# A change to a kernel

A Trainium2 kernel in Tile for eight cores. Each change is traced through the code before it is run; then its result is given, and at the end why.

## The inputs

From the reference program:

~~~python
D_MODEL = 1024
BATCH = 1
SEQ = 2048
DEPTH = 1
N_META = 16
D_SSM = D_MODEL // 2
D_POOL = D_MODEL - D_SSM
SSM_GROUP = 16
SSM_GROUPS = D_SSM // SSM_GROUP
SSM_STATE = 64
POOL_WINDOWS = (2, 4, 8, 16)
POOL_GROUPS = len(POOL_WINDOWS)
POOL_GROUP_DIM = D_POOL // POOL_GROUPS
D_FF = ((8 * D_MODEL // 3 + 255) // 256) * 256
STEP_MIN = 1e-3
STEP_MAX = 1e-1
EPS = 1e-6
kernel_name = "hymba_s5_multiscale_pool_hybrid"
_first_inputs = setup_float32
_narrow_inputs = setup_float32
~~~

The reference program's inputs, by name, type and shape, before any split over the cores:

~~~text
x: bfloat16 [1, 2048, 1024]
meta_tokens: bfloat16 [16, 1024]
norm1_g: bfloat16 [1, 1024]
w_in: bfloat16 [1, 1024, 1024]
ssm_lambda_re: bfloat16 [1, 32, 64]
ssm_lambda_im: bfloat16 [1, 32, 64]
ssm_log_step: bfloat16 [1, 32]
ssm_b_re: bfloat16 [1, 32, 64, 16]
ssm_b_im: bfloat16 [1, 32, 64, 16]
ssm_c_re: bfloat16 [1, 32, 16, 64]
ssm_c_im: bfloat16 [1, 32, 16, 64]
ssm_d: bfloat16 [1, 32, 16]
ssm_glu_w: bfloat16 [1, 32, 16, 16]
ssm_glu_b: bfloat16 [1, 32, 16]
ssm_norm_g: bfloat16 [1, 512]
pool_w: bfloat16 [1, 4, 128, 128]
pool_scale: bfloat16 [1, 4, 128]
pool_norm_g: bfloat16 [1, 512]
w_out: bfloat16 [1, 1024, 1024]
norm2_g: bfloat16 [1, 1024]
w_gate: bfloat16 [1, 1024, 2816]
w_up: bfloat16 [1, 1024, 2816]
w_down: bfloat16 [1, 2816, 1024]
final_norm_g: bfloat16 [1024]
~~~

## The kernel

This version passes the check below.

~~~python
import math
from contextlib import ExitStack
import ml_dtypes
import numpy as np
from concourse import bass, mybir
BF = mybir.dt.bfloat16
F32 = mybir.dt.float32
ACT = mybir.ActivationFunctionType
OP = mybir.AluOpType
GROUPS = [list(range(8))]
EIGHT = ("core_a", "core_b", "hbm")
D = 1024
FF = 2816
NF = FF // 128
EPS = 1e-6
WINDOWS = (2, 4, 8, 16)
TWO_PI = 6.2831850
MAGIC = 12582912.0
GELU_A = 0.7978845608028654
GELU_B = 0.044715
NC = 258
NP = 9 + NC
IN_FLIGHT = 3
SYNC = mybir.DependencyInfo(mybir.DependencyClass.Sync, mybir.DependencyReason.DATA)
def input_shard_spec():
    return {
        "ssm_lambda_re": (None, EIGHT, None),
        "ssm_lambda_im": (None, EIGHT, None),
        "ssm_log_step": (None, EIGHT),
        "ssm_b_re": (None, EIGHT, None, None),
        "ssm_b_im": (None, EIGHT, None, None),
        "ssm_c_re": (None, EIGHT, None, None),
        "ssm_c_im": (None, EIGHT, None, None),
        "ssm_d": (None, EIGHT, None),
        "ssm_glu_w": (None, EIGHT, None, None),
        "ssm_glu_b": (None, EIGHT, None),
    }
def _band_tables():
    rows = np.arange(128)
    main = np.zeros((128, 4, 128), np.float32)
    halo = np.zeros((2, 48, 2, 4, 128), np.float32)
    lag = rows[None, :] - rows[:, None]
    hlag = rows[None, :] - (np.arange(16) - 16)[:, None]
    for k, w in enumerate(WINDOWS):
        main[:, k, :] = ((lag >= 0) & (lag < w)) / w - (lag == 0)
        m = ((hlag >= 0) & (hlag < w)) / w
        halo[0, 32:48, 0, k, :] = m
        halo[1, 0:16, 0, k, :] = m
        halo[:, 16:32, 1, k, :] = m
    return main.astype(ml_dtypes.bfloat16), halo.astype(ml_dtypes.bfloat16)
def kernel(tc, ins, outs):
    with ExitStack() as top:
        _body(tc, tc.nc, ins, outs[0], top)
def _body(tc, nc, ins, out, top):
    V, S, G, T = nc.vector, nc.scalar, nc.gpsimd, nc.tensor
    E = mybir.EngineType
    top.enter_context(tc.manual_schedule(engines={E.PE, E.DVE, E.Activation}))
    pid = nc.sync.partition_id()
    main_np, halo_np = _band_tables()
    band_d = nc.inline_tensor(main_np, name="band_main")
    bandh_d = nc.inline_tensor(halo_np, name="band_halo")
    ident_d = nc.inline_tensor(np.eye(128).astype(ml_dtypes.bfloat16), name="ident_c")
    blk = np.zeros((128, 8), np.float32)
    blk[np.arange(128), np.arange(128) // 16] = 1.0
    blk_d = nc.inline_tensor(blk.astype(ml_dtypes.bfloat16), name="blk_c")
    ramp = np.zeros((128, NP), np.float32)
    ramp[:, :9] = np.arange(9)
    ramp[:, 9:] = np.arange(NC)
    ramp_d = nc.inline_tensor(ramp, name="ramp_c")
    a = top.enter_context(tc.sbuf_pool(name="sb", bufs=1))
    psum = top.enter_context(tc.psum_pool(name="psum", bufs=1))
    def bank(name, tag, dtype=F32, shape=(512,)):
        return psum.tile([128, *shape], dtype, name=name, tag=tag, bufs={"c": 3, "m": 2, "f": 3}[tag])
    def tile(name, shape, dtype=BF, tag=None, bufs=1):
        return a.tile(list(shape), dtype, name=name, tag=tag or name, bufs=bufs)
    x = ins["x"]
    xb = tile("xb", [128, 2, D])
    def load_x(t):
        nc.sync.dma_start(out=xb[:, t, :], in_=x[0, bass.ds(pid * 128 + 1024 * t, 128), :])
    nhalf = tile("nhalf", [128, 4], F32)
    dummy = tile("dummy", [128, 1], F32)
    V.memset(nhalf[:], -0.5)
    quarter = tile("quarter", [128, 2], F32)
    V.memset(quarter[:, 0:1], 0.25)
    V.memset(quarter[:, 1:2], 0.0)
    phalf = tile("phalf", [128, 1], F32)
    V.memset(phalf[:], 0.5)
    S.activation(out=dummy[:], in_=nhalf[:, 0:1], func=ACT.Exp)
    load_x(0)
    ident = tile("ident", [128, 128])
    nc.sync.dma_start(out=ident[:], in_=ident_d[:, :])
    lam = tile("lam", [128, 2, 2])
    lst = tile("lst", [128, 2])
    nc.scalar.dma_start(out=lam[:, 0, :], in_=ins["ssm_lambda_re"][0].rearrange("(j g) p -> (g p) j", g=2))
    nc.scalar.dma_start(out=lam[:, 1, :], in_=ins["ssm_lambda_im"][0].rearrange("(j g) p -> (g p) j", g=2))
    ls = ins["ssm_log_step"][0].rearrange("(j g) -> g j", g=2)
    for gl in range(2):
        nc.scalar.dma_start(out=lst[gl * 64 : gl * 64 + 64, :], in_=ls[gl].partition_broadcast(64))
    g1 = tile("g1", [128, 8])
    G.dma_start(out=g1[:], in_=ins["norm1_g"][0].rearrange("(k p) -> p k", p=128))
    bb = tile("bb", [128, 2, 2, 16])
    cn = tile("cn", [64, 2, 2, 64])
    ramp_t = tile("ramp_t", [128, NP], F32)
    G.dma_start(out=ramp_t[:], in_=ramp_d[:, :])
    G.dma_start(out=bb[:, 0], in_=ins["ssm_b_re"][0].rearrange("(j g) p h -> (g p) j h", g=2))
    G.dma_start(out=bb[:, 1], in_=ins["ssm_b_im"][0].rearrange("(j g) p h -> (g p) j h", g=2))
    for ri, nm in enumerate(("ssm_c_re", "ssm_c_im")):
        cv = ins[nm][0].rearrange("g h p -> (g h) p")
        G.dma_start(out=cn[:, ri], in_=cv.unsqueeze(1).to_broadcast([64, 2, 64]))
    winl = [tile(f"winl{i}", [128, 4, 512], tag=f"S1{i}") for i in range(2)]
    w_in = ins["w_in"][0].rearrange("(k p) n -> p k n", p=128)
    for i in range(2):
        nc.sync.dma_start(out=winl[i][:], in_=w_in[:, 4 * i : 4 * i + 4, 0:512])
    load_x(1)
    xhm = tile("xhm", [48, D], tag="ypT")
    xblk = x[0].rearrange("(b r) d -> b r d", r=16)
    nc.sync.dma_start(out=xhm[0:16, :], in_=xblk[bass.ds((pid * 8 + 127) % 128, 1)].rearrange("o r d -> (o r) d"))
    nc.sync.dma_start(out=xhm[16:32, :], in_=xblk[bass.ds(pid * 8 + 63, 1)].rearrange("o r d -> (o r) d"))
    nc.sync.dma_start(out=xhm[32:48, :], in_=ins["meta_tokens"][:, :])
    wown = tile("wown", [128, 8, 64])
    nc.sync.dma_start(out=wown[:], in_=w_in[:, :, bass.ds(pid * 64, 64)])
    winv = tile("winv", [128, 8, 512], tag="S3")
    for i in range(2):
        nc.sync.dma_start(out=winv[:, 4 * i : 4 * i + 4, :], in_=w_in[:, 4 * i : 4 * i + 4, 512:1024])
    d2 = tile("d2", [128, 1])
    gb = tile("gb", [128, 1])
    gw = tile("gw", [128, 16])
    for par in range(2):
        sl = slice(par * 64, par * 64 + 64)
        nc.sync.dma_start(out=d2[sl, :], in_=ins["ssm_d"][0].rearrange("g (h o) -> (g h) o", o=1))
        nc.sync.dma_start(out=gb[sl, :], in_=ins["ssm_glu_b"][0].rearrange("g (h o) -> (g h) o", o=1))
        nc.sync.dma_start(out=gw[sl, :], in_=ins["ssm_glu_w"][0].rearrange("g h k -> (g h) k"))
    blk_t = tile("blk_t", [128, 8])
    nc.sync.dma_start(out=blk_t[:], in_=blk_d[:, :])
    band = tile("band", [128, 4, 128])
    bandh = tile("bandh", [48, 2, 4, 128])
    nc.sync.dma_start(out=band[:], in_=band_d[:, :, :])
    notfirst = (pid + 7) // 8
    nc.sync.dma_start(out=bandh[:], in_=bandh_d[bass.ds(notfirst, 1)].rearrange("o p t w n -> (o p) t w n"))
    pw = tile("pw", [128, 4, 128])
    nc.sync.dma_start(out=pw[:], in_=ins["pool_w"][0].rearrange("g c d -> c g d"))
    psc = tile("psc", [128, 4])
    nc.sync.dma_start(out=psc[:], in_=ins["pool_scale"][0].rearrange("g d -> d g"))
    gs = tile("gs", [128, 4])
    gp = tile("gp", [128, 4])
    nc.sync.dma_start(out=gp[:], in_=ins["pool_norm_g"][0].rearrange("(k p) -> p k", p=128))
    sg_view = ins["ssm_norm_g"][0].rearrange("(r m c) -> r c m", r=8, m=4)
    w_out = ins["w_out"][0]
    wop = tile("wop", [128, 4, D], tag="S5")
    nc.sync.dma_start(out=wop[:], in_=w_out[512:1024, :].rearrange("(k p) n -> p k n", p=128))
    wos = tile("wos", [128, 4, D], tag="S6")
    wsr = w_out[0:512, :].rearrange("(r m c) n -> r c m n", r=8, m=4)
    for r in range(8):
        nc.sync.dma_start(out=gs[r * 16 : r * 16 + 16, :], in_=sg_view[r])
    for r in range(8):
        nc.sync.dma_start(out=wos[r * 16 : r * 16 + 16], in_=wsr[r])
    g2 = tile("g2", [128, 8])
    nc.sync.dma_start(out=g2[:], in_=ins["norm2_g"][0].rearrange("(k p) -> p k", p=128))
    gfin = tile("gfin", [128, D])
    nc.sync.dma_start(out=gfin[:], in_=ins["final_norm_g"][:].partition_broadcast(128))
    sent = []
    def paced(out_ap, in_ap):
        i = nc.sync.dma_start(out=out_ap, in_=in_ap)
        if len(sent) >= IN_FLIGHT:
            tc.add_manual_dep(i.ins, sent[-IN_FLIGHT], SYNC, reason="pace")
        sent.append(i.ins.name)
    wview = [ins[n][0].rearrange("(k p) n -> p k n", p=128) for n in ("w_gate", "w_up")]
    wgu = []
    starts = (0, 256, 768, 1280, 1792)
    for i, c0 in enumerate(starts):
        wdt = 256 if i == 0 else 512
        wt = tile(f"wgu{i}", [128, 2, 8, wdt])
        wgu.append([(lambda k, co, wt=wt, gu=gu: wt[:, gu, k, co : co + 128]) for gu in range(2)])
        for s0 in range(0, wdt, 256):
            for gu in range(2):
                for kh in range(2):
                    ks = slice(4 * kh, 4 * kh + 4)
                    paced(wt[:, gu, ks, s0 : s0 + 256], wview[gu][:, ks, c0 + s0 : c0 + s0 + 256])
    ones = tile("ones", [128, 1])
    V.memset(ones[:], 1.0)
    X1 = tile("X1", [128, 2, 2, 8, 64], tag="Q")
    V.memset(X1[:], 0.0)
    X2 = tile("X2", [128, 2, 2, 10, 64])
    Bk = tile("Bk", [128, 2, 2, 64])
    V.memset(X2[:], 0.0)
    V.memset(Bk[:], 0.0)
    stat = tile("stat", [128, 64], F32)
    nstat = [0]
    def scol(n=1):
        nstat[0] += n
        return stat[:, nstat[0] - n : nstat[0]]
    def rstd_of(sumsq, n, parts=128, div=1.0):
        w = sumsq.shape[1]
        tmp, dst = scol(w), scol(w)
        V.tensor_scalar(out=tmp[:parts], in0=sumsq, scalar1=1.0 / (n * div), scalar2=EPS, op0=OP.mult, op1=OP.add)
        G.tensor_tensor(out=dst[:parts], in0=tmp[:parts], in1=nhalf[:parts, :w], op=OP.pow)
        return dst
    n1T, u2, yT, n2T, St, py, pBs, gts, zss, uTs = ([None, None] for _ in range(10))
    winu = tile("winu", [128, 8, 4, 128], tag="S2")
    g1f = tile("g1f", [128, 8], F32)
    def sumsq_in(src, parts):
        junk = tile("junk", [128, D])
        sq = scol()
        S.activation(out=junk[:parts, :], in_=src, func=ACT.Square, accum_out=sq[:parts])
        return sq
    def scale_in(src, parts, sq):
        r = rstd_of(sq[:parts], D, parts)
        xn = tile("xn", [128, D], tag="xn", bufs=2)
        V.tensor_scalar(out=xn[:parts, :], in0=src, scalar1=r[:parts], scalar2=None, op0=OP.mult)
        return xn
    def transpose_in(xn, parts, dst, tag):
        pt = bank("pt", tag, BF, (8, 128))
        for k in range(8):
            T.transpose(pt[:, k, :parts], xn[:parts, k * 128 : k * 128 + 128], ident[:parts, :parts])
        S.copy(out=dst[:, 0:4], in_=pt[:, 0:4, :parts])
        V.tensor_copy(out=dst[:, 4:8], in_=pt[:, 4:8, :parts])
    def scale_winu(ks, eng):
        for k in ks:
            o = winu[:, k].rearrange("p m (s y) -> p s m y", s=8)
            i = winl[k // 4][:, k % 4, :].rearrange("p (s m y) -> p s m y", s=8, m=4)
            if eng is V:
                V.tensor_scalar(out=o, in0=i, scalar1=g1f[:, k : k + 1], scalar2=None, op0=OP.mult)
            else:
                S.activation(out=o, in_=i, func=ACT.Copy, scale=g1f[:, k : k + 1])
    def u_matmul(t):
        pu = bank("pu", "c")
        for k in range(8):
            for m in range(4):
                T.matmul(pu[:, m * 128 : m * 128 + 128], winu[:, k, m, :], n1T[t][:, k, :],
                         start=(k == 0 and m == 0), stop=(k == 7), skip_group_check=True)
        return pu
    def u_send(t, pu, engs):
        uT = tile("uT", [128, 8, 64], tag="uy", bufs=2)
        for r, eng in enumerate(engs):
            eng(
                out=uT[:, 4 * r : 4 * r + 4].rearrange("p m (j c) -> p m j c", j=4),
                in_=pu[:].rearrange("p (m c j r) -> p r m j c", m=4, r=2, j=4)[:, r],
            )
        u2[t] = tile(f"u2_{t}", [128, 8, 64])
        with tc.collective(replica_groups=GROUPS, shared_outs=[u2[t][:]], sems=1) as cc:
            inc = cc.remote_dma_broadcast_einops(
                u2[t][:], uT[:], remote_sem=cc.sems[0], rearrange="R (S c) q f -> S (q c) R f"
            )
            cc.wait_inc(cc.sems[0], inc, acquire=[u2[t][:]])
    pr = tile("pr", [128, 48], F32)
    stp, lrt, alr, turn, den, crr, cii, t0, t1, t2 = (pr[:, 2 * i : 2 * i + 2] for i in range(10))
    chunk_turn, nr, li, t3 = pr[:, 20:22], pr[:, 22:24], pr[:, 24:26], pr[:, 26:28]
    sq0 = sumsq_in(xb[:, 0, :], 128)
    S.activation(out=stp, in_=lst[:], func=ACT.Exp)
    V.tensor_copy(out=g1f[:], in_=g1[:])
    V.tensor_scalar(out=lrt, in0=lam[:, 0, :], scalar1=-1e-4, scalar2=None, op0=OP.min)
    V.tensor_copy(out=li, in_=lam[:, 1, :])
    V.tensor_tensor(out=t0, in0=lrt, in1=lrt, op=OP.mult)
    V.tensor_tensor(out=t1, in0=li, in1=li, op=OP.mult)
    V.tensor_tensor(out=den, in0=t0, in1=t1, op=OP.add)
    V.reciprocal(out=den, in_=den)
    r0 = rstd_of(sq0[:], D)
    V.tensor_tensor(out=alr, in0=lrt, in1=stp, op=OP.mult)
    V.scalar_tensor_tensor(out=turn, in0=lam[:, 1, :], scalar=1.0 / (2 * math.pi), in1=stp, op0=OP.mult, op1=OP.mult)
    pmag = tile("pmag", [128, 2, 9], F32)
    for jj in range(2):
        S.activation(out=pmag[:, jj, :], in_=ramp_t[:, 0:9], func=ACT.Exp, scale=alr[:, jj : jj + 1])
    pc = bank("pc", "f", BF, (2, 64))
    for ri in range(2):
        T.transpose(pc[:, ri, :], cn[:, ri, :, :], ident[:64, :64])
    ph = tile("ph", [128, 2, 2, NP], F32, tag="ffT1")
    tab = tile("tab", [128, 2, 2, NP], F32)
    for jj in range(2):
        for cs, off in ((0, 0.25), (1, 0.0)):
            V.tensor_scalar(out=ph[:, cs, jj, 0:9], in0=ramp_t[:, 0:9], scalar1=turn[:, jj : jj + 1], scalar2=off, op0=OP.mult, op1=OP.add)
    def reduce_turns(cols):
        V.tensor_scalar(out=tab[:, :, :, cols], in0=ph[:, :, :, cols], scalar1=MAGIC, scalar2=-MAGIC, op0=OP.add, op1=OP.add)
        V.tensor_tensor(out=ph[:, :, :, cols], in0=ph[:, :, :, cols], in1=tab[:, :, :, cols], op=OP.subtract)
    def sines(cols):
        S.activation(out=tab[:, :, :, cols], in_=ph[:, :, :, cols], func=ACT.Sin, scale=TWO_PI)
    S.activation(out=dummy[:], in_=nhalf[:, 0:1], func=ACT.Sin)
    reduce_turns(slice(0, 9))
    sines(slice(0, 9))
    V.tensor_scalar(out=t2, in0=turn, scalar1=8.0, scalar2=None, op0=OP.mult)
    V.tensor_scalar(out=t3, in0=t2, scalar1=MAGIC, scalar2=-MAGIC, op0=OP.add, op1=OP.add)
    V.tensor_tensor(out=chunk_turn, in0=t2, in1=t3, op=OP.subtract)
    xn0 = tile("xn", [128, D], tag="xn", bufs=2)
    for hh in range(2):
        cs = slice(hh * 512, hh * 512 + 512)
        V.tensor_scalar(out=xn0[:, cs], in0=xb[:, 0, cs], scalar1=r0, scalar2=None, op0=OP.mult)
    n1T[0] = tile("n1T0", [128, 8, 128], tag="nT0")
    n1hT = tile("n1hT", [128, 8, 48])
    n1T[1] = tile("n1T1", [128, 8, 128], tag="nT1")
    scale_winu(range(0, 4), V)
    transpose_in(xn0, 128, n1T[0], "m")
    scale_winu((4, 5, 6), V)
    scale_winu((7,), S)
    pu = u_matmul(0)
    sqh = sumsq_in(xhm[:], 48)
    sq1 = sumsq_in(xb[:, 1, :], 128)
    Ct = tile("Ct", [128, 2, 2, 16], F32)
    for gl in range(2):
        q = slice(gl * 64, gl * 64 + 64)
        S.copy(out=Ct[q], in_=pc[q].rearrange("p r (j g h) -> p r j g h", j=2, g=2)[:, :, :, gl, :])
    xnh = scale_in(xhm[:], 48, sqh)
    xn1 = scale_in(xb[:, 1, :], 128, sq1)
    u_send(0, pu, (S.copy, V.tensor_copy))
    for jj in range(2):
        for cs in range(2):
            S.activation(out=ph[:, cs, jj, 9:], in_=ramp_t[:, 9:], func=ACT.Identity, scale=chunk_turn[:, jj : jj + 1], bias=quarter[:, cs : cs + 1])
    pw_t = tile("pw_t", [128, 2, 2, 9], F32)
    V.tensor_tensor(out=pw_t[:], in0=tab[:, :, :, 0:9], in1=pmag[:].unsqueeze(1).to_broadcast([128, 2, 2, 9]), op=OP.mult)
    Pr, Pi = pw_t[:, 0], pw_t[:, 1]
    V.tensor_scalar(out=nr, in0=Pr[:, :, 1], scalar1=-1.0, scalar2=None, op0=OP.add)
    V.tensor_tensor(out=t0, in0=nr, in1=lrt, op=OP.mult)
    V.tensor_tensor(out=t1, in0=Pi[:, :, 1], in1=li, op=OP.mult)
    V.tensor_tensor(out=t2, in0=Pi[:, :, 1], in1=lrt, op=OP.mult)
    V.tensor_tensor(out=t3, in0=nr, in1=li, op=OP.mult)
    V.tensor_tensor(out=t0, in0=t0, in1=t1, op=OP.add)
    V.tensor_tensor(out=t2, in0=t2, in1=t3, op=OP.subtract)
    V.tensor_tensor(out=crr, in0=t0, in1=den, op=OP.mult)
    V.tensor_tensor(out=cii, in0=t2, in1=den, op=OP.mult)
    bbar = tile("bbar", [128, 2, 2, 16], F32)
    bt = tile("bt", [128, 2, 2, 16], F32)
    crb = crr.unsqueeze(2).to_broadcast([128, 2, 16])
    cib = cii.unsqueeze(2).to_broadcast([128, 2, 16])
    V.tensor_tensor(out=bbar[:, 0], in0=bb[:, 0], in1=crb, op=OP.mult)
    V.tensor_tensor(out=bt[:, 0], in0=bb[:, 1], in1=cib, op=OP.mult)
    V.tensor_tensor(out=bbar[:, 1], in0=bb[:, 1], in1=crb, op=OP.mult)
    V.tensor_tensor(out=bt[:, 1], in0=bb[:, 0], in1=cib, op=OP.mult)
    V.tensor_tensor(out=bbar[:, 0], in0=bbar[:, 0], in1=bt[:, 0], op=OP.subtract)
    V.tensor_tensor(out=bbar[:, 1], in0=bbar[:, 1], in1=bt[:, 1], op=OP.add)
    def outer(dst, pw_view, vec, n, eng=V):
        eng.tensor_tensor(
            out=dst,
            in0=pw_view.unsqueeze(3).to_broadcast([128, 2, n, 16]),
            in1=vec.unsqueeze(2).to_broadcast([128, 2, n, 16]),
            op=OP.mult,
        )
    def spread(dstX, lo, n, ri, pa, pb, op, eng=V):
        for gl in range(2):
            q = slice(gl * 64, gl * 64 + 64)
            for jj in range(2):
                g = 2 * jj + gl
                eng.tensor_tensor(
                    out=dstX[q, ri, jj, lo : lo + n, g * 16 : g * 16 + 16], in0=pa[q, jj], in1=pb[q, jj], op=op
                )
    prod = tile("prod", [128, 4, 2, 8, 16], F32, tag="P")
    rev = lambda p: p[:, :, 7::-1]
    outer(prod[:, 0], rev(Pr), bbar[:, 0], 8)
    outer(prod[:, 1], rev(Pi), bbar[:, 1], 8)
    spread(X1, 0, 8, 0, prod[:, 0], prod[:, 1], OP.subtract)
    outer(prod[:, 2], rev(Pr), bbar[:, 1], 8)
    outer(prod[:, 3], rev(Pi), bbar[:, 0], 8)
    spread(X1, 0, 8, 1, prod[:, 2], prod[:, 3], OP.add)
    for gl in range(2):
        q = slice(gl * 64, gl * 64 + 64)
        for jj in range(2):
            g = 2 * jj + gl
            G.tensor_copy(out=Bk[q, :, jj, g * 16 : g * 16 + 16], in_=bbar[q, :, jj, :])
    transpose_in(xnh, 48, n1hT, "m")
    V.tensor_tensor(out=wown[:], in0=wown[:], in1=g1[:].unsqueeze(2).to_broadcast([128, 8, 64]), op=OP.mult)
    pm = bank("pm", "m", shape=(8,))
    for par in range(2):
        for k in range(8):
            T.matmul(pm[par * 64 : par * 64 + 64, :], wown[:, k, :], n1hT[:, k, 32 + par : 48 : 2], start=(k == 0), stop=(k == 7))
    u2m = tile("u2m", [128, 4, 2])
    transpose_in(xn1, 128, n1T[1], "m")
    V.tensor_copy(out=u2m[:], in_=pm[:].rearrange("p (c j) -> p j c", c=2))
    Wst = tile("Wst", [128, 4, 4, 128])
    ptx = []
    for ri in range(2):
        ptx.append(bank("ptx", "f", BF, (8, 128)))
        for jj in range(2):
            for j in range(4):
                T.transpose(ptx[ri][:, jj * 4 + j, :], X1[:, ri, jj, 2 * j : 2 * j + 2, :], ident[:])
    reduce_turns(slice(9, 139))
    for ri in range(2):
        (V.tensor_copy if ri == 0 else S.copy)(
            out=Wst[:, :, 2 * ri : 2 * ri + 2, :], in_=ptx[ri][:].rearrange("p (a b) c -> p b a c", a=2)
        )
    sines(slice(9, 139))
    cosc, sinc = tab[:, 0, :, 9:], tab[:, 1, :, 9:]
    decay = tile("decay", [128, 2, 2, 130], F32)
    for jj in range(2):
        G.tensor_scalar(out=decay[:, jj], in0=ramp_t[:, 9:139].unsqueeze(1).to_broadcast([128, 2, 130]), scalar1=0.5, scalar2=pmag[:, jj, 8:9], op0=OP.is_gt, op1=OP.mult)
    prodc = tile("prodc", [128, 4, 2, 9, 16], F32, tag="ffT0")
    nPi = tile("nPi", [128, 2, 9], F32)
    G.tensor_scalar(out=nPi[:], in0=Pi, scalar1=-1.0, scalar2=None, op0=OP.mult)
    outer(prodc[:, 0], Pr, Ct[:, 0], 9, G)
    outer(prodc[:, 1], Pi, Ct[:, 1], 9, G)
    spread(X2, 1, 9, 0, prodc[:, 0], prodc[:, 1], OP.subtract, G)
    outer(prodc[:, 2], nPi[:], Ct[:, 0], 9, G)
    outer(prodc[:, 3], Pr, Ct[:, 1], 9, G)
    spread(X2, 1, 9, 1, prodc[:, 2], prodc[:, 3], OP.subtract, G)
    zbig = tile("zbig", [128, 8, 2, 130], F32, tag="zbig")
    carry = tile("carry", [128, 2, 2, 1], F32)
    def state_in(t):
        pB = pBs[t] = [bank(f"pB{jj}", "c", shape=(2, 130)) for jj in range(2)]
        for jj in range(2):
            started = False
            if t == 0:
                for ri in range(2):
                    for j in range(4):
                        T.matmul(pB[jj][:, ri, 0:2], Wst[:, j, ri * 2 + jj, :], u2m[:, j, :], start=not started, stop=False, skip_group_check=True)
                        started = True
            for ri in range(2):
                for j in range(4):
                    T.matmul(pB[jj][:, ri, 2:130], Wst[:, j, ri * 2 + jj, :], u2[t][:, :, j * 16 : j * 16 + 16],
                             start=not started, stop=(j == 3), skip_group_check=True)
                    started = True
    def intra(t):
        py[t] = bank("py", "c", shape=(128, 4))
        first = True
        for dl in range(4):
            for j in range(dl, 4):
                T.matmul(py[t][:, :, j], Km[:, dl, :], u2[t][:, :, (j - dl) * 16 : (j - dl) * 16 + 16],
                         start=first, stop=False, skip_group_check=True)
                first = False
    def chain(t, jj):
        lo, base = (0, 0) if t == 0 else (2, 128)
        n = 130 - lo
        if jj == 0:
            St[t] = tile("St", [128, 2, 2, 128], bufs=2)
        zin, z, r1, r2 = (zbig[:, 4 * jj + i] for i in range(4))
        Bv = pBs[t][jj][:, :, lo:130]
        cb = cosc[:, jj, base + lo : base + 130].unsqueeze(1).to_broadcast([128, 2, n])
        sb = sinc[:, jj, base + lo : base + 130].unsqueeze(1).to_broadcast([128, 2, n])
        V.tensor_tensor(out=r1[:, :, lo:], in0=Bv, in1=cb, op=OP.mult)
        V.tensor_tensor(out=r2[:, :, lo:], in0=Bv, in1=sb, op=OP.mult)
        if t == 1:
            V.memset(zin[:, :, 0:1], 0.0)
            V.tensor_copy(out=zin[:, :, 1:2], in_=carry[:, jj])
        yield
        V.tensor_tensor(out=zin[:, 0, lo:], in0=r1[:, 0, lo:], in1=r2[:, 1, lo:], op=OP.add)
        V.tensor_tensor(out=zin[:, 1, lo:], in0=r1[:, 1, lo:], in1=r2[:, 0, lo:], op=OP.subtract)
        yield
        V.tensor_tensor_scan(
            out=z.rearrange("p a c -> p (a c)"), data0=decay[:, jj].rearrange("p r c -> p (r c)"),
            data1=zin.rearrange("p a c -> p (a c)"), initial=0.0, op0=OP.mult, op1=OP.add,
        )
        yield
        cb = cosc[:, jj, base + 1 : base + 129].unsqueeze(1).to_broadcast([128, 2, 128])
        sb = sinc[:, jj, base + 1 : base + 129].unsqueeze(1).to_broadcast([128, 2, 128])
        V.tensor_tensor(out=r1[:, :, 0:128], in0=z[:, :, 1:129], in1=cb, op=OP.mult)
        V.tensor_tensor(out=r2[:, :, 0:128], in0=z[:, :, 1:129], in1=sb, op=OP.mult)
        yield
        V.tensor_tensor(out=St[t][:, jj, 0], in0=r1[:, 0, 0:128], in1=r2[:, 1, 0:128], op=OP.subtract)
        V.tensor_tensor(out=St[t][:, jj, 1], in0=r1[:, 1, 0:128], in1=r2[:, 0, 0:128], op=OP.add)
        if t == 0:
            G.tensor_copy(out=carry[:, jj], in_=z[:, :, 129:130])
    def state_out(t, jj):
        for j in range(4):
            for ri in range(2):
                T.matmul(py[t][:, :, j], X2[:, ri, jj, 2 + 2 * j : 4 + 2 * j, :], St[t][:, jj, ri],
                         start=False, stop=(jj == 1 and j == 3 and ri == 1), skip_group_check=True)
    def gelu(t, jh):
        if jh == 0:
            gts[t] = tile("gt", [128, 128, 4], tag="gsq")
        js = slice(jh * 2, jh * 2 + 2)
        y = py[t][:, :, js]
        if t == 0:
            S.activation(out=gts[t][:, :, js], in_=y, func=ACT.Gelu_apprx_tanh)
        else:
            ysq = tile("ysq", [128, 128, 2], F32)
            y3 = tile("y3", [128, 128, 2], F32, tag="vh")
            S.activation(out=ysq[:], in_=y, func=ACT.Square)
            V.tensor_scalar(out=ysq[:], in0=ysq[:], scalar1=GELU_A * GELU_B, scalar2=GELU_A, op0=OP.mult, op1=OP.add)
            V.tensor_tensor(out=ysq[:], in0=ysq[:], in1=y, op=OP.mult)
            yield
            S.activation(out=ysq[:], in_=ysq[:], func=ACT.Tanh)
            S.activation(out=y3[:], in_=y, func=ACT.Copy, scale=0.5)
            V.scalar_tensor_tensor(out=gts[t][:, :, js], in0=ysq[:], scalar=1.0, in1=y3[:], op0=OP.add, op1=OP.mult)
        yield
    def glu(t, jh):
        if jh == 0:
            zss[t] = (tile("th", [128, 128, 4], tag="thy"), tile("zs", [128, 128, 4]))
        th, zs = zss[t]
        js = slice(jh * 2, jh * 2 + 2)
        pg = bank("pg", "m", shape=(128, 2))
        T.matmul(pg[:], Gk[:].rearrange("p a b -> p (a b)"), gts[t][:, :, js], start=True, stop=True)
        S.activation(out=th[:, :, js], in_=pg[:], func=ACT.Tanh, scale=0.5, bias=gbh[:])
        V.scalar_tensor_tensor(out=zs[:, :, js], in0=th[:, :, js], scalar=1.0, in1=gts[t][:, :, js], op0=OP.add, op1=OP.mult)
    def y_send(t):
        zs = zss[t][1]
        yT[t] = tile(f"yT{t}", [128, 8, 64], tag="uy", bufs=2)
        with tc.collective(replica_groups=GROUPS, shared_outs=[yT[t][:]], sems=1) as cc:
            inc = cc.remote_dma_broadcast_einops(
                yT[t][:], zs[:].rearrange("p (s c) j -> p s (c j)", s=8), remote_sem=cc.sems[0],
                rearrange="R (q c) S f -> S (R c) q f", sizes={"q": 8},
            )
            cc.wait_inc(cc.sems[0], inc, acquire=[yT[t][:]])
    h = tile("h", [128, 2, D], F32)
    vh = tile("vh", [48, 512])
    vts, pTs, yps, rps = ([None, None] for _ in range(4))
    def scale_winv():
        for k in range(8):
            S.activation(out=winv[:, k, :], in_=winv[:, k, :], func=ACT.Copy, scale=g1f[:, k : k + 1])
    def v_rows(lhs_of, parts, dst, tag):
        pv = bank("pv", tag)
        for k in range(8):
            T.matmul(pv[:parts, :], lhs_of(k), winv[:, k, :], start=(k == 0), stop=(k == 7))
        S.copy(out=dst, in_=pv[:parts, :])
    def v_tile(t, tag):
        vts[t] = tile("vt", [128, 512])
        v_rows(lambda k: n1T[t][:, k, :], 128, vts[t][:], tag)
    def rms_rows(sq):
        pss = bank("pss", "m", shape=(1,))
        for m in range(4):
            T.matmul(pss[:], sq[:, m, :], ones[:], start=(m == 0), stop=(m == 3))
        return pss
    def pool_band(t, tag):
        pb = bank("pb", tag, shape=(4, 128))
        for g in range(4):
            gsl = slice(g * 128, g * 128 + 128)
            T.matmul(pb[:, g], vts[t][:, gsl], band[:, g, :], start=True, stop=False)
            T.matmul(pb[:, g], vh[:, gsl], bandh[:, t, g, :], start=False, stop=True)
        pTs[t] = tile("pT", [128, 4, 128])
        S.copy(out=pTs[t][:], in_=pb[:])
    def pool_proj(t, tag):
        pb2 = bank("pb2", tag, shape=(4, 128))
        for g in range(4):
            T.matmul(pb2[:, g], pw[:, g, :], pTs[t][:, g, :], start=True, stop=True)
        sqp = tile("sqp", [128, 4, 128])
        for g in range(4):
            S.activation(out=sqp[:, g], in_=pb2[:, g], func=ACT.Square, scale=pscf[:, g : g + 1])
        yps[t] = tile("ypT", [128, 4, 128], tag="ypT")
        V.tensor_tensor(out=yps[t][:], in0=pb2[:], in1=pgain[:].unsqueeze(2).to_broadcast([128, 4, 128]), op=OP.mult)
        return sqp
    def pool_rms(t, sqp):
        rps[t] = rstd_of(rms_rows(sqp)[:], 512)
    def pool_out(t, nh, tag):
        cs = slice(nh * 512, nh * 512 + 512)
        po = bank("po", tag)
        for m in range(4):
            T.matmul(po[:], yps[t][:, m, :], wop[:, m, cs], start=(m == 0), stop=(m == 3))
        V.scalar_tensor_tensor(out=h[:, t, cs], in0=po[:], scalar=rps[t], in1=xb[:, t, cs], op0=OP.mult, op1=OP.add)
    mixed = [None, None]
    def mix_in(t):
        sq = tile("sqs", [128, 4, 64, 2], tag="gsq")
        yv = yT[t][:].rearrange("p (r m) f -> p m r f", r=2)
        ym = tile("ym", [128, 4, 64, 2], tag="thy")
        V.tensor_tensor(out=ym[:].rearrange("p m f r -> p m r f"), in0=yv, in1=gs[:].unsqueeze(2).unsqueeze(3).to_broadcast([128, 4, 2, 64]), op=OP.mult)
        V.tensor_tensor(out=sq[:].rearrange("p m f r -> p m r f"), in0=yv, in1=yv, op=OP.mult)
        pss = rms_rows(sq[:].rearrange("p m f r -> p m (f r)"))
        r = rstd_of(pss[:], 512, div=4.0)
        rh = scol()
        G.tensor_tensor(out=rh, in0=r, in1=phalf[:], op=OP.mult)
        mixed[t] = (ym[:].rearrange("p m f r -> p m (f r)"), rh, scol(2))
    def mix_out(t, nh, tag):
        ymv, rh, ss = mixed[t]
        cs = slice(nh * 512, nh * 512 + 512)
        po = bank("pos", tag)
        for m in range(4):
            T.matmul(po[:], ymv[:, m, :], wos[:, m, cs], start=(m == 0), stop=(m == 3))
        V.scalar_tensor_tensor(out=h[:, t, cs], in0=po[:], scalar=rh, in1=h[:, t, cs], op0=OP.mult, op1=OP.add)
        junk = tile("junk", [128, D])
        S.activation(out=junk[:, 0:512], in_=h[:, t, cs], func=ACT.Square, accum_out=ss[:, nh : nh + 1])
    def mix_norm(t, tag):
        ss = mixed[t][2]
        tot = scol()
        V.tensor_tensor(out=tot, in0=ss[:, 0:1], in1=ss[:, 1:2], op=OP.add)
        r2 = rstd_of(tot, D)
        xn = tile("xn", [128, D], tag="xn", bufs=2)
        pt = bank("pt2", tag, BF, (8, 128))
        for nh in range(2):
            cs = slice(nh * 512, nh * 512 + 512)
            V.tensor_scalar(out=xn[:, cs], in0=h[:, t, cs], scalar1=r2, scalar2=None, op0=OP.mult)
        yield
        for k in range(8):
            T.transpose(pt[:, k, :], xn[:, k * 128 : k * 128 + 128], ident[:])
        n2T[t] = tile(f"n2T{t}", [128, 8, 128], tag=f"nT{t}")
        V.tensor_tensor(out=n2T[t][:, 0:5], in0=pt[:, 0:5], in1=g2[:, 0:5].unsqueeze(2).to_broadcast([128, 5, 128]), op=OP.mult)
        for k in range(5, 8):
            S.activation(out=n2T[t][:, k], in_=pt[:, k], func=ACT.Copy, scale=g2f[:, k : k + 1])
    def gate_up(t, f, ffT):
        ci, co = (0, f * 128) if f < 2 else (1 + (f - 2) // 4, (f - 2) % 4 * 128)
        pf = bank("pf", "f", shape=(2, 128))
        for gu in range(2):
            for k in range(8):
                T.matmul(pf[:, gu, :], wgu[ci][gu](k, co), n2T[t][:, k, :], start=(k == 0), stop=(k == 7))
        sl = tile("sl", [128, 128], bufs=3)
        S.activation(out=sl[:], in_=pf[:, 0, :], func=ACT.Silu)
        V.tensor_tensor(out=ffT[:, f, :], in0=pf[:, 1, :], in1=sl[:], op=OP.mult)
    ov = out[0].rearrange("(t s i) d -> t i s d", t=2, s=8)
    def down(t, nh, ffT, tag, ss):
        cs = slice(nh * 512, nh * 512 + 512)
        pd = bank("pd", tag)
        for f in range(NF):
            T.matmul(pd[:], ffT[:, f, :], wd(f)[:, cs], start=(f == 0), stop=(f == NF - 1))
        V.tensor_tensor(out=h[:, t, cs], in0=pd[:], in1=h[:, t, cs], op=OP.add)
        jk = tile("junk", [128, D])
        S.activation(out=jk[:, 0:512], in_=h[:, t, cs], func=ACT.Square, accum_out=ss[:, nh : nh + 1])
    def finish(t, ss):
        tot = scol()
        V.tensor_tensor(out=tot, in0=ss[:, 0:1], in1=ss[:, 1:2], op=OP.add)
        r = rstd_of(tot, D)
        ob = tile("ob", [128, D], tag="xn", bufs=2)
        V.scalar_tensor_tensor(out=ob[:], in0=h[:, t, :], scalar=r, in1=gfin[:], op0=OP.mult, op1=OP.mult)
        gat = tile("gat", [128, 8, D], tag="wgu1")
        with tc.collective(replica_groups=GROUPS, shared_outs=[gat[:]], sems=1) as cc:
            inc = cc.remote_dma_broadcast_einops(gat[:], ob[:], remote_sem=cc.sems[0], repeat="R p f -> S p R f")
            cc.wait_inc(cc.sems[0], inc, acquire=[gat[:]])
        nc.sync.dma_start(out=ov[t], in_=gat[:])
    pu1 = u_matmul(1)
    u_send(1, pu1, (S.copy, S.copy))
    state_in(0)
    scale_winv()
    Gk = tile("Gk", [128, 8, 16])
    G.tensor_tensor(out=Gk[:], in0=blk_t[:].unsqueeze(2).to_broadcast([128, 8, 16]), in1=gw[:].unsqueeze(1).to_broadcast([128, 8, 16]), op=OP.mult)
    gbh = tile("gbh", [128, 1], F32)
    list(chain(0, 0))
    S.activation(out=dummy[:], in_=nhalf[:, 0:1], func=ACT.Gelu_apprx_tanh)
    v_rows(lambda k: n1hT[:, k, :], 48, vh[:], "f")
    v_tile(0, "f")
    g2f = tile("g2f", [128, 8], F32)
    pscf = tile("pscf", [128, 4], F32)
    pgain = tile("pgain", [128, 4], F32)
    Km = tile("Km", [128, 4, 128])
    d2f = tile("d2f", [128, 1], F32)
    pk = bank("pk", "m")
    for par in range(2):
        lo = 1 - par
        for n, (ri, jj) in enumerate(((0, 0), (0, 1), (1, 0), (1, 1))):
            T.matmul(pk[par * 64 : par * 64 + 64, :], Bk[:, ri, jj, :], X2[:, ri, jj, lo : lo + 8, :], start=(n == 0), stop=(n == 3))
    V.tensor_copy(out=d2f[:], in_=d2[:])
    V.scalar_tensor_tensor(out=Km[:, 0, :], in0=ident[:], scalar=d2f[:], in1=pk[:, 0:128], op0=OP.mult, op1=OP.add)
    S.copy(out=Km[:, 1:4, :], in_=pk[:, 128:512].rearrange("p (a b) -> p a b", a=3))
    list(chain(0, 1))
    V.tensor_scalar(out=gbh[:], in0=gb[:], scalar1=0.5, scalar2=None, op0=OP.mult)
    V.tensor_copy(out=pscf[:], in_=psc[:])
    V.tensor_tensor(out=pgain[:], in0=psc[:], in1=gp[:], op=OP.mult)
    V.tensor_copy(out=g2f[:], in_=g2[:])
    intra(0)
    pool_band(0, "f")
    state_out(0, 0)
    state_out(0, 1)
    for jh in range(2):
        list(gelu(0, jh))
    for jh in range(2):
        glu(0, jh)
    y_send(0)
    sqp = pool_proj(0, "f")
    state_in(1)
    pool_rms(0, sqp)
    S.activation(out=dummy[:], in_=nhalf[:, 0:1], func=ACT.Silu)
    reduce_turns(slice(139, NP))
    sines(slice(139, NP))
    pool_out(0, 0, "f")
    pool_out(0, 1, "f")
    c10 = chain(1, 0)
    mix_in(0)
    mix_out(0, 0, "f")
    mix_out(0, 1, "f")
    next(c10)
    norm0 = mix_norm(0, "f")
    next(norm0)
    v_tile(1, "m")
    intra(1)
    pool_band(1, "m")
    list(norm0)
    ffT = [tile("ffT0", [128, NF, 128]), None]
    c0 = FF - 512
    w5 = [
        [tile("w5g0", [128, 4, 512], tag="P"), tile("w5g1", [128, 4, 512], tag="Q")],
        [tile(f"w5u{i}", [128, 4, 512], tag=f"S1{i}") for i in range(2)],
    ]
    wgu.append([(lambda k, co, gu=gu: w5[gu][k // 4][:, k % 4, co : co + 128]) for gu in range(2)])
    for s0 in (0, 256):
        for gu in range(2):
            for kh in range(2):
                paced(w5[gu][kh][:, :, s0 : s0 + 256], wview[gu][:, 4 * kh : 4 * kh + 4, c0 + s0 : c0 + s0 + 256])
    wdv = ins["w_down"][0].rearrange("(f p) n -> p f n", p=128)
    wdt = [None] * 6
    def load_wd():
        for tag, i in (("S2", 0), ("S3", 1), ("Wst", 5), ("S5", 2), ("zbig", 3), ("S6", 4)):
            f0, f1 = 4 * i, min(NF, 4 * i + 4)
            wdt[i] = tile(f"wd{i}", [128, f1 - f0, D], tag=tag)
            for f in range(f0, f1, 2):
                paced(wdt[i][:, f - f0 : f - f0 + 2], wdv[:, f : f + 2])
    wd = lambda f: wdt[f // 4][:, f % 4]
    def rest():
        yield from c10
        yield
        yield from chain(1, 1)
        yield
        state_out(1, 0)
        yield
        state_out(1, 1)
        yield
        sqp = pool_proj(1, "m")
        yield
        yield from gelu(1, 0)
        pool_rms(1, sqp)
        glu(1, 0)
        yield
        yield from gelu(1, 1)
        glu(1, 1)
        y_send(1)
        yield
        pool_out(1, 0, "m")
        yield
        pool_out(1, 1, "m")
        yield
        yield
        yield
        mix_in(1)
        yield
        mix_out(1, 0, "c")
        yield
        mix_out(1, 1, "c")
        yield
        yield from mix_norm(1, "c")
    extra = rest()
    for f in range(NF):
        gate_up(0, f, ffT[0])
        next(extra, None)
    for _ in extra:
        pass
    load_wd()
    ffT[1] = tile("ffT1", [128, NF, 128])
    for f in range(NF):
        gate_up(1, f, ffT[1])
    ssd = [scol(2), scol(2)]
    down(0, 0, ffT[0], "c", ssd[0])
    down(0, 1, ffT[0], "c", ssd[0])
    finish(0, ssd[0])
    down(1, 0, ffT[1], "f", ssd[1])
    down(1, 1, ffT[1], "f", ssd[1])
    finish(1, ssd[1])
~~~

## The check

Each version is built for the chip and then run in the instruction-level simulator with its race detector on. The run must end, and the outputs must be finite and agree with the reference within bounds. A version can fail by a data race, a semaphore race, a deadlock, NaN or inf, wrong values, a read of memory that it has not written, or a refusal by the build. The simulator fills memory that was never written with NaN and refuses most reads of bytes that still belong to an earlier tile. Tile gives a tile its slot at its first write; tiles of one tag take their slots in the order in which the code first writes them, while other ready work may be reordered; a deadlock over slots is found when the kernel is built.

## Change 1, to the kernel above

~~~diff
--- before.py
+++ after.py
@@ -3,6 +3,8 @@
 import ml_dtypes
 import numpy as np
 from concourse import bass, mybir
+from concourse.libnrt import logical_to_physical_core_id
+from concourse.replica_groups import PhysicalAddress, get_dma_mask_from_physical
 BF = mybir.dt.bfloat16
 F32 = mybir.dt.float32
 ACT = mybir.ActivationFunctionType
@@ -83,8 +85,6 @@
     quarter = tile("quarter", [128, 2], F32)
     V.memset(quarter[:, 0:1], 0.25)
     V.memset(quarter[:, 1:2], 0.0)
-    phalf = tile("phalf", [128, 1], F32)
-    V.memset(phalf[:], 0.5)
     S.activation(out=dummy[:], in_=nhalf[:, 0:1], func=ACT.Exp)
     load_x(0)
     ident = tile("ident", [128, 128])
@@ -242,6 +242,9 @@
                 u2[t][:], uT[:], remote_sem=cc.sems[0], rearrange="R (S c) q f -> S (q c) R f"
             )
             cc.wait_inc(cc.sems[0], inc, acquire=[u2[t][:]])
+    def scale_winv():
+        for k in range(8):
+            S.activation(out=winv[:, k, :], in_=winv[:, k, :], func=ACT.Copy, scale=g1f[:, k : k + 1])
     pr = tile("pr", [128, 48], F32)
     stp, lrt, alr, turn, den, crr, cii, t0, t1, t2 = (pr[:, 2 * i : 2 * i + 2] for i in range(10))
     chunk_turn, nr, li, t3 = pr[:, 20:22], pr[:, 22:24], pr[:, 24:26], pr[:, 26:28]
@@ -260,9 +263,6 @@
     pmag = tile("pmag", [128, 2, 9], F32)
     for jj in range(2):
         S.activation(out=pmag[:, jj, :], in_=ramp_t[:, 0:9], func=ACT.Exp, scale=alr[:, jj : jj + 1])
-    pc = bank("pc", "f", BF, (2, 64))
-    for ri in range(2):
-        T.transpose(pc[:, ri, :], cn[:, ri, :, :], ident[:64, :64])
     ph = tile("ph", [128, 2, 2, NP], F32, tag="ffT1")
     tab = tile("tab", [128, 2, 2, NP], F32)
     for jj in range(2):
@@ -291,6 +291,9 @@
     scale_winu((4, 5, 6), V)
     scale_winu((7,), S)
     pu = u_matmul(0)
+    pc = bank("pc", "f", BF, (2, 64))
+    for ri in range(2):
+        T.transpose(pc[:, ri, :], cn[:, ri, :, :], ident[:64, :64])
     sqh = sumsq_in(xhm[:], 48)
     sq1 = sumsq_in(xb[:, 1, :], 128)
     Ct = tile("Ct", [128, 2, 2, 16], F32)
@@ -300,9 +303,6 @@
     xnh = scale_in(xhm[:], 48, sqh)
     xn1 = scale_in(xb[:, 1, :], 128, sq1)
     u_send(0, pu, (S.copy, V.tensor_copy))
-    for jj in range(2):
-        for cs in range(2):
-            S.activation(out=ph[:, cs, jj, 9:], in_=ramp_t[:, 9:], func=ACT.Identity, scale=chunk_turn[:, jj : jj + 1], bias=quarter[:, cs : cs + 1])
     pw_t = tile("pw_t", [128, 2, 2, 9], F32)
     V.tensor_tensor(out=pw_t[:], in0=tab[:, :, :, 0:9], in1=pmag[:].unsqueeze(1).to_broadcast([128, 2, 2, 9]), op=OP.mult)
     Pr, Pi = pw_t[:, 0], pw_t[:, 1]
@@ -325,6 +325,19 @@
     V.tensor_tensor(out=bt[:, 1], in0=bb[:, 0], in1=cib, op=OP.mult)
     V.tensor_tensor(out=bbar[:, 0], in0=bbar[:, 0], in1=bt[:, 0], op=OP.subtract)
     V.tensor_tensor(out=bbar[:, 1], in0=bbar[:, 1], in1=bt[:, 1], op=OP.add)
+    transpose_in(xnh, 48, n1hT, "m")
+    V.tensor_tensor(out=wown[:], in0=wown[:], in1=g1[:].unsqueeze(2).to_broadcast([128, 8, 64]), op=OP.mult)
+    transpose_in(xn1, 128, n1T[1], "m")
+    pu1 = u_matmul(1)
+    for jj in range(2):
+        for cs in range(2):
+            S.activation(out=ph[:, cs, jj, 9:], in_=ramp_t[:, 9:], func=ACT.Identity, scale=chunk_turn[:, jj : jj + 1], bias=quarter[:, cs : cs + 1])
+    scale_winv()
+    pm = bank("pm", "m", shape=(8,))
+    for par in range(2):
+        for k in range(8):
+            T.matmul(pm[par * 64 : par * 64 + 64, :], wown[:, k, :], n1hT[:, k, 32 + par : 48 : 2], start=(k == 0), stop=(k == 7))
+    u2m = tile("u2m", [128, 4, 2])
     def outer(dst, pw_view, vec, n, eng=V):
         eng.tensor_tensor(
             out=dst,
@@ -353,14 +366,6 @@
         for jj in range(2):
             g = 2 * jj + gl
             G.tensor_copy(out=Bk[q, :, jj, g * 16 : g * 16 + 16], in_=bbar[q, :, jj, :])
-    transpose_in(xnh, 48, n1hT, "m")
-    V.tensor_tensor(out=wown[:], in0=wown[:], in1=g1[:].unsqueeze(2).to_broadcast([128, 8, 64]), op=OP.mult)
-    pm = bank("pm", "m", shape=(8,))
-    for par in range(2):
-        for k in range(8):
-            T.matmul(pm[par * 64 : par * 64 + 64, :], wown[:, k, :], n1hT[:, k, 32 + par : 48 : 2], start=(k == 0), stop=(k == 7))
-    u2m = tile("u2m", [128, 4, 2])
-    transpose_in(xn1, 128, n1T[1], "m")
     V.tensor_copy(out=u2m[:], in_=pm[:].rearrange("p (c j) -> p j c", c=2))
     Wst = tile("Wst", [128, 4, 4, 128])
     ptx = []
@@ -488,9 +493,6 @@
     h = tile("h", [128, 2, D], F32)
     vh = tile("vh", [48, 512])
     vts, pTs, yps, rps = ([None, None] for _ in range(4))
-    def scale_winv():
-        for k in range(8):
-            S.activation(out=winv[:, k, :], in_=winv[:, k, :], func=ACT.Copy, scale=g1f[:, k : k + 1])
     def v_rows(lhs_of, parts, dst, tag):
         pv = bank("pv", tag)
         for k in range(8):
@@ -535,13 +537,11 @@
         sq = tile("sqs", [128, 4, 64, 2], tag="gsq")
         yv = yT[t][:].rearrange("p (r m) f -> p m r f", r=2)
         ym = tile("ym", [128, 4, 64, 2], tag="thy")
-        V.tensor_tensor(out=ym[:].rearrange("p m f r -> p m r f"), in0=yv, in1=gs[:].unsqueeze(2).unsqueeze(3).to_broadcast([128, 4, 2, 64]), op=OP.mult)
-        V.tensor_tensor(out=sq[:].rearrange("p m f r -> p m r f"), in0=yv, in1=yv, op=OP.mult)
+        S.activation(out=sq[:].rearrange("p m f r -> p m r f"), in_=yv, func=ACT.Square)
+        V.tensor_tensor(out=ym[:].rearrange("p m f r -> p m r f"), in0=yv, in1=gsh[:].unsqueeze(2).unsqueeze(3).to_broadcast([128, 4, 2, 64]), op=OP.mult)
         pss = rms_rows(sq[:].rearrange("p m f r -> p m (f r)"))
         r = rstd_of(pss[:], 512, div=4.0)
-        rh = scol()
-        G.tensor_tensor(out=rh, in0=r, in1=phalf[:], op=OP.mult)
-        mixed[t] = (ym[:].rearrange("p m f r -> p m (f r)"), rh, scol(2))
+        mixed[t] = (ym[:].rearrange("p m f r -> p m (f r)"), r, scol(2))
     def mix_out(t, nh, tag):
         ymv, rh, ss = mixed[t]
         cs = slice(nh * 512, nh * 512 + 512)
@@ -592,15 +592,34 @@
         r = rstd_of(tot, D)
         ob = tile("ob", [128, D], tag="xn", bufs=2)
         V.scalar_tensor_tensor(out=ob[:], in0=h[:, t, :], scalar=r, in1=gfin[:], op0=OP.mult, op1=OP.mult)
-        gat = tile("gat", [128, 8, D], tag="wgu1")
-        with tc.collective(replica_groups=GROUPS, shared_outs=[gat[:]], sems=1) as cc:
-            inc = cc.remote_dma_broadcast_einops(gat[:], ob[:], remote_sem=cc.sems[0], repeat="R p f -> S p R f")
-            cc.wait_inc(cc.sems[0], inc, acquire=[gat[:]])
-        nc.sync.dma_start(out=ov[t], in_=gat[:])
-    pu1 = u_matmul(1)
+        for arm in tc.SwitchCoreId([mybir.EngineType.Pool], n=256):
+            rank = arm.logical % 8
+            phys = [logical_to_physical_core_id(arm.logical - rank + r, arm.node_id_4) for r in range(8)]
+            masks = [get_dma_mask_from_physical(p, phys[0]) for p in phys]
+            if rank == 0:
+                if t == 0:
+                    cc.wait_entry_barrier(synchronizes=[g[:] for g in gat])
+                cc.wait_inc(cc.sems[t], sum(bin(m).count("1") for m in masks[1:]), acquire=[gat[t][:]])
+            else:
+                to = PhysicalAddress.from_phys(phys[0], node_id=arm.node_id_4)
+                cc.remote_dma(
+                    gat[t][:, rank - 1], ob[:], remote_sem=cc.sems[t], pid=to.pnc, routing_id=to.rid,
+                    dma_engine_mask=masks[rank],
+                )
+        nc.sync.dma_start(out=ov[t, :, 0], in_=ob[:])
+        nc.sync.dma_start(out=ov[t, :, 1:8], in_=gat[t][:])
     u_send(1, pu1, (S.copy, S.copy))
+    Km = tile("Km", [128, 4, 128])
+    d2f = tile("d2f", [128, 1], F32)
+    pk = bank("pk", "m")
+    for par in range(2):
+        lo = 1 - par
+        for n, (ri, jj) in enumerate(((0, 0), (0, 1), (1, 0), (1, 1))):
+            T.matmul(pk[par * 64 : par * 64 + 64, :], Bk[:, ri, jj, :], X2[:, ri, jj, lo : lo + 8, :], start=(n == 0), stop=(n == 3))
+    V.tensor_copy(out=d2f[:], in_=d2[:])
+    V.scalar_tensor_tensor(out=Km[:, 0, :], in0=ident[:], scalar=d2f[:], in1=pk[:, 0:128], op0=OP.mult, op1=OP.add)
+    S.copy(out=Km[:, 1:4, :], in_=pk[:, 128:512].rearrange("p (a b) -> p a b", a=3))
     state_in(0)
-    scale_winv()
     Gk = tile("Gk", [128, 8, 16])
     G.tensor_tensor(out=Gk[:], in0=blk_t[:].unsqueeze(2).to_broadcast([128, 8, 16]), in1=gw[:].unsqueeze(1).to_broadcast([128, 8, 16]), op=OP.mult)
     gbh = tile("gbh", [128, 1], F32)
@@ -611,19 +630,11 @@
     g2f = tile("g2f", [128, 8], F32)
     pscf = tile("pscf", [128, 4], F32)
     pgain = tile("pgain", [128, 4], F32)
-    Km = tile("Km", [128, 4, 128])
-    d2f = tile("d2f", [128, 1], F32)
-    pk = bank("pk", "m")
-    for par in range(2):
-        lo = 1 - par
-        for n, (ri, jj) in enumerate(((0, 0), (0, 1), (1, 0), (1, 1))):
-            T.matmul(pk[par * 64 : par * 64 + 64, :], Bk[:, ri, jj, :], X2[:, ri, jj, lo : lo + 8, :], start=(n == 0), stop=(n == 3))
-    V.tensor_copy(out=d2f[:], in_=d2[:])
-    V.scalar_tensor_tensor(out=Km[:, 0, :], in0=ident[:], scalar=d2f[:], in1=pk[:, 0:128], op0=OP.mult, op1=OP.add)
-    S.copy(out=Km[:, 1:4, :], in_=pk[:, 128:512].rearrange("p (a b) -> p a b", a=3))
     list(chain(0, 1))
     V.tensor_scalar(out=gbh[:], in0=gb[:], scalar1=0.5, scalar2=None, op0=OP.mult)
     V.tensor_copy(out=pscf[:], in_=psc[:])
+    gsh = tile("gsh", [128, 4])
+    V.tensor_scalar(out=gsh[:], in0=gs[:], scalar1=0.5, scalar2=None, op0=OP.mult)
     V.tensor_tensor(out=pgain[:], in0=psc[:], in1=gp[:], op=OP.mult)
     V.tensor_copy(out=g2f[:], in_=g2[:])
     intra(0)
@@ -639,21 +650,21 @@
     state_in(1)
     pool_rms(0, sqp)
     S.activation(out=dummy[:], in_=nhalf[:, 0:1], func=ACT.Silu)
-    reduce_turns(slice(139, NP))
-    sines(slice(139, NP))
     pool_out(0, 0, "f")
     pool_out(0, 1, "f")
     c10 = chain(1, 0)
     mix_in(0)
     mix_out(0, 0, "f")
     mix_out(0, 1, "f")
-    next(c10)
+    reduce_turns(slice(139, NP))
     norm0 = mix_norm(0, "f")
     next(norm0)
+    sines(slice(139, NP))
+    next(c10)
     v_tile(1, "m")
     intra(1)
+    list(norm0)
     pool_band(1, "m")
-    list(norm0)
     ffT = [tile("ffT0", [128, NF, 128]), None]
     c0 = FF - 512
     w5 = [
@@ -710,6 +721,8 @@
     for f in range(NF):
         gate_up(0, f, ffT[0])
         next(extra, None)
+        if f < 8:
+            next(extra, None)
     for _ in extra:
         pass
     load_wd()
@@ -717,9 +730,13 @@
     for f in range(NF):
         gate_up(1, f, ffT[1])
     ssd = [scol(2), scol(2)]
-    down(0, 0, ffT[0], "c", ssd[0])
-    down(0, 1, ffT[0], "c", ssd[0])
-    finish(0, ssd[0])
-    down(1, 0, ffT[1], "f", ssd[1])
-    down(1, 1, ffT[1], "f", ssd[1])
-    finish(1, ssd[1])
+    gat = [tile(f"gat{t}", [128, 7, D], tag=f"wgu{1 + t}") for t in range(2)]
+    for g in gat:
+        G.memset(g[:], 0.0)
+    with tc.collective(replica_groups=GROUPS, shared_outs=[g[:] for g in gat], sems=2) as cc:
+        down(0, 0, ffT[0], "c", ssd[0])
+        down(0, 1, ffT[0], "c", ssd[0])
+        finish(0, ssd[0])
+        down(1, 0, ffT[1], "f", ssd[1])
+        down(1, 1, ffT[1], "f", ssd[1])
+        finish(1, ssd[1])
~~~

### Trace

1. The hunks, in order.
 - Two imports. `phalf` and its memset go.
 - `scale_winv` is defined earlier.
 - `pc` (tag "f") and its transposes move behind `u_matmul(0)`.
 - The `Identity` fills of `ph[..., 9:]`, `transpose_in(xnh)`, the `wown` scaling, `transpose_in(xn1)`, `u_matmul(1)`, `scale_winv()`, `pm` and `u2m` are regrouped before `outer`.
 - `mix_in`: the square goes to ScalarE, `ym` uses `gsh`, `rh` goes.
 - `finish`: a core switch, `cc.remote_dma` to rank 0, two output DMAs.
 - `Km`, `d2f`, `pk` move before `state_in(0)`; `gsh` [128, 4] is new.
 - `reduce_turns(139..)`, `sines(139..)` and `next(c10)` move; `list(norm0)` precedes `pool_band(1)`.
 - `rest()` advances twice for f < 8.
 - `gat0`, `gat1` take tags wgu1, wgu2; one collective with two semaphores surrounds the tail.

2. Removed names. `phalf` was read only at `in1=phalf[:]`, which also goes. `scale_winv` reads `winv` and `g1f`, both assigned above its new call. `gsh`, `cc` and `gat` are closure names of `_body`, assigned before `mix_in(0)` and `finish(0)` are called.

3. Tag "m", two slots, first writes: pt(x0), pt(xh), pt(x1), `pm`, `pk`. Could a slot wait on an instruction behind it on its own queue? pt(x1) takes pt(x0)'s slot, whose two copies are issued earlier. `pm` needs pt(xh), copied inside its `transpose_in`. `pk` needs pt(x1), likewise copied. `pm` stays in its bank until `V.tensor_copy(out=u2m...)`, after the spreads on VectorE, and those wait for no later TensorE work. No cycle.

4. Tag "f": `pc`, `ptx`, `ptx`, then the later banks, in the old order. `pc` is written before `S.copy(out=Ct[q]...)` reads it. Tag "c": `pu`, `pu1`, pB0, pB1, `py`, pB0, pB1, `py`, unchanged. The first pB can use the third slot; the second needs `pu`, emptied by `u_send(0)`; `py` needs `pu1`, emptied by `u_send(1)`, still issued before `state_in(0)`. This closes.

5. Tag "xn": xn0, xnh, xn1, two from `mix_norm`, two `ob`. xn1 reuses xn0's slot after `transpose_in(xn0...)`, issued earlier on TensorE. The regrouping does not alter those first writes.

6. `pk` now precedes `state_in(0)` on TensorE. It needs `Bk` and `X2`, both from GpSimd work that depends on `bbar`, `Ct` and `pw_t`; none of these needs `state_in`. `u_send(1)` waits on `pu1` and its ScalarE copies. `Km` is written before `intra(0)`.

7. Is `tab` complete when `next(c10)` reads it? For t = 1, base = 128 and lo = 2, so `cosc` columns 130 to 257 are `tab` columns 139 to 266, and NP = 267. `reduce_turns(slice(139, NP))` and `sines(slice(139, NP))` now both stand above `next(c10)`. The t = 0 chains read up to `tab` column 138, covered by `sines(slice(9, 139))`. The `Identity` fill of `ph` still precedes both reductions, and `ph`'s slot goes to `ffT1` only in the second gate loop.

8. Scale algebra in `mix_in`. `zs` is (1 + tanh) times the gelu value, twice the gated result. Before: zs·gs·(r·0.5). After: zs·(0.5·gs)·r. Halving in bf16 is exact for ordinary values, so `gsh` gives the same product. `div=4.0` remains in `r`. `gsh` is written by VectorE before `intra(0)`, and `mix_in(0)` is later.

9. The new ScalarE `Square`: SBUF input and output, the partition dimension plus three free dimensions, as the old VectorE form had. The Trainium skill's ScalarE page lists Square and puts no partition shuffle in it. Its `gsq` slot waits for `gt`'s readers in `glu`, already issued; `yT[t]` depends on sends issued earlier on every core. ScalarE may stall there, but nothing `yT` needs stands behind it.

10. Doubled advance. `gate_up(0, f)` reads `n2T[0]` and weights and writes `ffT0`; `rest()` uses tags "m" and "c". Trips f = 0..7 run two segments each and later trips one, until `rest()` is used up at f = 18; the loop `for _ in extra` then finds nothing left. The order inside `rest()` is fixed, so `gt`, `sqs`, `th`, `ym` keep their sequence. `y3` takes `vh`'s tag; `vh`'s last reader is `pool_band(1, "m")`, issued before `rest()`. This holds for the swapped `list(norm0)` too, since `n2T0` replaces `n1T0`, last read by `v_tile(0)`.

11. `gat` space. wgu1 and wgu2 are 2·8·512·2 = 16384 B per partition; `gat` is 7·1024·2 = 14336 B. It fits. Memset on GpSimd targets SBUF, after all of `gate_up(1)` is issued, so the tile slot waits for the old weight readers. The slot is then initialised on every core.

12. Can a peer write into rank 0's `gat` before its memset? Both `gat` tiles are `shared_outs` of the collective, opened after the memsets. Rank 0, which sends nothing, calls `cc.wait_entry_barrier` once at t = 0. The senders' own wait sits inside `cc.remote_dma` and the collective, whose lines are not printed; no printed line shows it absent.

13. Semaphores. Semaphore t is used by finish(t) only, so t = 1 arrivals cannot fill the t = 0 count. Rank 0 expects the total set bits of masks[1:], and rank r sends with `masks[r]`, built by the same call on the same core pair. The seven senders and seven summands agree. Rank 0's Pool wait at t = 0 holds up its later pow in finish(1), but no peer's send needs that pow.

14. Layout. `ov[t]` is i, s, d with row t·1024 + s·128 + i, and rank r owns rows pid·128 + 1024·t. Rank 0 writes s = 0 from `ob` and s = 1..7 from slots 0..6; rank 7 fills slot 6. The two output DMAs touch disjoint rows. The gat DMA follows the wait with `acquire=[gat[t][:]]`.

15. On ranks 1 to 7 the output is not the whole answer: their own rows go to s = 0 and zeros to the rest. Does the check compare those copies? The printed lines do not say. The explicit zero fill keeps those bytes finite and initialised, and a gather aimed at rank 0 alone fits a result taken from core 0. This stays a risk of wrong values.

16. Weighing. No cycle, early read or count mismatch was found. The riskiest new access is the remote write into rank 0's `gat`, closed for rank 0's later read by the per-t `cc.wait_inc`, and for the senders by the collective opened after the memset. The open doubt is the incomplete output of the other seven cores. The forecast is a pass.

Verdict before the run: it passes the check (chance of passing: 74 in 100).

### Result

The version passed the check.

## Why change 1 passed

A near version read memory that it had not written, or went out of bounds:

~~~text
concourse.bass_interp.WorkerFailure: Worker process crashed during simulation: 3 (exit code 1)
Worker 3 raised RuntimeError: Attempt to read data for sbuf tensor gat_1944 (id: 180) accessed memory that's potentially conflicting with
- wgu1_195 (line 77, id: 37)
~~~

From that version to this one:

~~~diff
--- before.py
+++ after.py
@@ -593,21 +593,20 @@
         ob = tile("ob", [128, D], tag="xn", bufs=2)
         V.scalar_tensor_tensor(out=ob[:], in0=h[:, t, :], scalar=r, in1=gfin[:], op0=OP.mult, op1=OP.mult)
-        gat = tile("gat", [128, 7, D], tag="wgu1")
-        with tc.collective(replica_groups=GROUPS, shared_outs=[gat[:]], sems=1) as cc:
-            for arm in tc.SwitchCoreId([mybir.EngineType.Pool], n=128):
-                rank = arm.logical % 8
-                phys = [logical_to_physical_core_id(arm.logical - rank + r) for r in range(8)]
-                masks = [get_dma_mask_from_physical(p, phys[0]) for p in phys]
-                if rank == 0:
-                    cc.wait_entry_barrier(synchronizes=[gat[:]])
-                    cc.wait_inc(cc.sems[0], sum(bin(m).count("1") for m in masks[1:]), acquire=[gat[:]])
-                else:
-                    to = PhysicalAddress.from_phys(phys[0], node_id=arm.node_id_4)
-                    cc.remote_dma(
-                        gat[:, rank - 1], ob[:], remote_sem=cc.sems[0], pid=to.pnc, routing_id=to.rid,
-                        dma_engine_mask=masks[rank],
-                    )
+        for arm in tc.SwitchCoreId([mybir.EngineType.Pool], n=256):
+            rank = arm.logical % 8
+            phys = [logical_to_physical_core_id(arm.logical - rank + r, arm.node_id_4) for r in range(8)]
+            masks = [get_dma_mask_from_physical(p, phys[0]) for p in phys]
+            if rank == 0:
+                if t == 0:
+                    cc.wait_entry_barrier(synchronizes=[g[:] for g in gat])
+                cc.wait_inc(cc.sems[t], sum(bin(m).count("1") for m in masks[1:]), acquire=[gat[t][:]])
+            else:
+                to = PhysicalAddress.from_phys(phys[0], node_id=arm.node_id_4)
+                cc.remote_dma(
+                    gat[t][:, rank - 1], ob[:], remote_sem=cc.sems[t], pid=to.pnc, routing_id=to.rid,
+                    dma_engine_mask=masks[rank],
+                )
         nc.sync.dma_start(out=ov[t, :, 0], in_=ob[:])
-        nc.sync.dma_start(out=ov[t, :, 1:8], in_=gat[:])
+        nc.sync.dma_start(out=ov[t, :, 1:8], in_=gat[t][:])
     u_send(1, pu1, (S.copy, S.copy))
     Km = tile("Km", [128, 4, 128])
@@ -732,8 +731,12 @@
         gate_up(1, f, ffT[1])
     ssd = [scol(2), scol(2)]
-    down(0, 0, ffT[0], "c", ssd[0])
-    down(0, 1, ffT[0], "c", ssd[0])
-    finish(0, ssd[0])
-    down(1, 0, ffT[1], "f", ssd[1])
-    down(1, 1, ffT[1], "f", ssd[1])
-    finish(1, ssd[1])
+    gat = [tile(f"gat{t}", [128, 7, D], tag=f"wgu{1 + t}") for t in range(2)]
+    for g in gat:
+        G.memset(g[:], 0.0)
+    with tc.collective(replica_groups=GROUPS, shared_outs=[g[:] for g in gat], sems=2) as cc:
+        down(0, 0, ffT[0], "c", ssd[0])
+        down(0, 1, ffT[0], "c", ssd[0])
+        finish(0, ssd[0])
+        down(1, 0, ffT[1], "f", ssd[1])
+        down(1, 1, ffT[1], "f", ssd[1])
+        finish(1, ssd[1])
~~~

The easiest place to break is `nc.sync.dma_start(out=ov[t, :, 1:8], in_=gat[t][:])`. It stands after the `tc.SwitchCoreId` arms, so all eight cores execute it, yet the remote writes fill `gat` only on rank 0. Ranks 1 to 7 run `cc.remote_dma(...)`, whose destination is rank 0's tile, and never fill their own.

`G.memset(g[:], 0.0)` closes this. Each core writes both tiles locally, so the bytes of `wgu1` and `wgu2` pass to `gat0` and `gat1`, and later reads find zeros or, on rank 0, arrived rows.

The near version had `gat = tile("gat", [128, 7, D], tag="wgu1")` with no memset, and the same output DMA. Worker 3 stopped because its read of `gat_1944` touched bytes still belonging to `wgu1_195`. The message names both tiles but no instruction; the reader is the output DMA, since no other printed line reads `gat`. The deciding rule is the stated check: most reads of bytes that still belong to an earlier tile are refused, here the output DMA's read of `gat`.

On rank 0, `cc.wait_entry_barrier(synchronizes=[g[:] for g in gat])` covers both zeroed tiles. `cc.wait_inc(..., acquire=[gat[t][:]])` makes the later output read wait for the seven senders' count.

On a chip. No chip run of this version is shown, and a pass in the simulator leaves that open.

The trace in hindsight. Step 11 decided it: "The slot is then initialised on every core"; step 15 adds that the fill keeps the other ranks' bytes "finite and initialised".

Step 13 is false in "Rank 0's Pool wait at t = 0 holds up its later pow" as far as it means `cc.wait_inc`: by default that only declares the count and holds no engine; later accesses to `gat[t]` wait for it.

The recounts hold: 16384 and 14336 B, `tab` columns 139 to 266 with `NP` 267, seven senders.

Step 16 ranks the remote write as riskiest, while the near version failed at the local read. Step 12 rested on left-out collective lines. The pass settles step 15's doubt for this check: the zero rows on ranks 1 to 7 are accepted.

To carry over. When an all-core gather becomes a send to one core, check that every core still running the read of the gather tile either receives all the bytes it reads or writes that tile locally first, especially where its slot held an earlier tile.
